# A change to a kernel

A Trainium2 kernel in raw Bass. Each change is traced through the code before it is run; then its result is given, and at the end why.

## The inputs

From the reference program:

~~~python
D_MODEL = 1024
BATCH = 1
SEQ = 128
DEPTH = 2
DEC_BATCH = 1
DEC_SEQ = 1024
PAST_LEN = 128
GRID_W = 64
Q_BLOCK = 128
ROPE_BASE = 10000.0
EPS = 1e-6
N_MIXERS = 4
GROUP_W = D_MODEL // N_MIXERS
D_MIX = N_MIXERS * GROUP_W
MLA_HEADS = 4
MLA_NOPE = 64
MLA_ROPE = 32
MLA_V = GROUP_W // MLA_HEADS
MLA_Q_RANK = D_MODEL // 4
MLA_KV_RANK = D_MODEL // 8
GQA_HEADS = 4
GQA_KV_HEADS = 2
GQA_HD = GROUP_W // GQA_HEADS
DIFF_HEADS = 4
DIFF_VD = GROUP_W // DIFF_HEADS
DIFF_HD = DIFF_VD // 2
HY_W = GROUP_W
HY_ORDER = 2
HY_CONV = 3
HY_EMB = 33
HY_BANDS = (HY_EMB - 1) // 2
HY_FFN = 64
HY_DECAY_MIN = 3.07
HY_DECAY_MAX = 15.35
SPLIT_SIZES = (MLA_Q_RANK, MLA_KV_RANK, MLA_ROPE, GROUP_W,
               GQA_HEADS * GQA_HD, GQA_KV_HEADS * GQA_HD, GQA_KV_HEADS * GQA_HD, GROUP_W,
               DIFF_HEADS * 2 * DIFF_HD, DIFF_HEADS * 2 * DIFF_HD, DIFF_HEADS * DIFF_VD, GROUP_W,
               3 * HY_W, GROUP_W)
P_IN = sum(SPLIT_SIZES)
~~~

The reference program's inputs, by name, type and shape:

~~~text
x_prompt: float32 [1, 128, 1024]
x_sample: float32 [1, 1024, 1024]
cache_mla_ckv: float32 [1, 2, 128, 128]
cache_mla_krope: float32 [1, 2, 128, 32]
cache_gqa_k: float32 [1, 2, 128, 2, 64]
cache_gqa_v: float32 [1, 2, 128, 2, 64]
cache_diff_k: float32 [1, 2, 128, 4, 64]
cache_diff_v: float32 [1, 2, 128, 4, 64]
c: float32 [1, 1024]
c_ctx: float32 [1024]
norm_pre: float32 [2, 1024]
norm_post: float32 [2, 1024]
ada_w: float32 [2, 1024, 3072]
ada_b: float32 [2, 3072]
w_in: float32 [2, 1024, 3488]
w_out: float32 [2, 1024, 1024]
mla_q_norm: float32 [2, 256]
mla_wq_b: float32 [2, 256, 384]
mla_kv_norm: float32 [2, 128]
mla_wkv_b: float32 [2, 128, 512]
gqa_q_norm: float32 [2, 64]
gqa_k_norm: float32 [2, 64]
diff_lq1: float32 [2, 32]
diff_lk1: float32 [2, 32]
diff_lq2: float32 [2, 32]
diff_lk2: float32 [2, 32]
diff_subln: float32 [2, 64]
hy_conv_w: float32 [2, 3, 768]
hy_conv_b: float32 [2, 768]
hy_fw1: float32 [2, 33, 64]
hy_fb1: float32 [2, 64]
hy_fw2: float32 [2, 64, 64]
hy_fb2: float32 [2, 64]
hy_fw3: float32 [2, 64, 1024]
hy_freq: float32 [2, 2, 64]
hy_decay: float32 [2, 256]
hy_bias: float32 [2, 2, 256]
~~~

## The kernel

This version passes the check below. Parts that the changes do not touch are left out, as marked.

~~~python
import math
from contextlib import ExitStack
import concourse.bass as bass
import numpy as np
from concourse import mybir
F32 = mybir.dt.float32
F32R = mybir.dt.float32r
ACT = mybir.ActivationFunctionType
ALU = mybir.AluOpType
AX = mybir.AxisListType
P = 128
D = 1024
# ... lines 13 to 15 left out
TT = NT + 1
TOK = TT * P
CACHE, PROMPT = NT, NT + 1
NKEY = NT + 2
GW = 256
# ... lines 21 to 23 left out
CHUNKS = {"hy0": (2464, 512), "hy1": (2976, 512), "mla": (0, 416), "mla_gate": (416, 256),
# ... lines 25 to 27 left out
LAST_JOB = {**{("ada", j): ("ada", j) for j in range(6)},
            ("hy0", 0): ("u", 3, 2), ("hy1", 0): ("gate", "hy", NT),
            ("mla", 0): ("proj", "mla", NT), ("mla_gate", 0): ("gate", "mla", 1, 2),
            ("gqa", 0): ("proj", "gqa", NT), ("gqa_gate", 0): ("gate", "gqa", 1, 2),
            ("diff", 0): ("proj", "diff1", NT), ("diff_vg", 0): ("gate", "diff", 1, 2)}
PARTS = ((0, 512), (512, 512), (1024, 128))
# ... lines 34 to 45 left out
A_HBIAS, A_DECAY = HT + 8320, HT + 8832
# ... lines 47 to 63 left out
QA = FREE
KA = QA + 4 * TOK
VV = KA + 4 * NKEY * P
KB = VV + NKEY * GW
PT = KB + 4 * NKEY * P
SLOTS = {"mla": PT, "gqa": KB, "diff0": KB, "diff1": KB}
PROB = {"mla": PT + 4 * 1152, "gqa": KB + 8 * 1152, "diff0": PT, "diff1": PT}
DD = PT + 5 * 1152
DQ, RS, RB, ROPE_DIFF = DD + GW, DD + 2 * GW, DD + 3 * GW, DD + 4 * GW
# ... lines 73 to 76 left out
TH = {"mla": GATE_T, "gqa": PT + 5504, "diff": KB + 4 * 1152}
# ... lines 78 to 94 left out
STAGES = ["filter", "norm", "hyena_in", "hyena", "mla", "gqa", "diff0", "diff1", "out"]
PAIRS = {"mla": ((0, 1), (2, 3)), "gqa": ((0, 1), (2, 3)), "diff0": ((0, 1),), "diff1": ((0, 1),)}
DK = {"mla": 96, "gqa": 64, "diff0": 32, "diff1": 32}
OUT_TILE = {"mla": 0, "gqa": 2, "diff0": 4, "diff1": 5, "hy": 6}
MAPS = {"mla": 1, "gqa": 1, "diff0": 2, "diff1": 2}
NSLOT = {"mla": 4, "gqa": 8, "diff0": 4, "diff1": 4}
QUERY_TILES = [(0, 1), (2, 3), (4, 5), (6, 7), (NT,)]
BLOCKS = {g: [(tiles, p) for tiles in QUERY_TILES for p in range(len(PAIRS[g]))] for g in PAIRS}
UNITS = {g: [(n, i, ti) for n, (tiles, p) in enumerate(BLOCKS[g]) for i in range(2) for ti in range(len(tiles))]
# ... lines 104 to 111 left out
def key_tiles(grp, n):
    return (PROMPT,) if BLOCKS[grp][n][0] == (NT,) else tuple(range(TT))
# ... lines 114 to 116 left out
    return sum(pieces(grp, x) for x in range(u)) + j
def piece_engine(grp, u, j):
    if MAPS[grp] == 2:
        return "scalar"
# ... lines 121 to 130 stand in the diff
def fills(grp, g):
    if grp == "diff0" and g < 5:
        return [("v", t) for t in ((0, 1), (2, 3), (4, 5), (6,), (7,))[g]]
    if MAPS[grp] == 2:
        return {9: [("gate", 1, slice(0, 4)), ("gate", 1, slice(4, KD))], 13: [("gate", 2, slice(0, KD))]}.get(g, [])
    return []
# ... lines 137 to 142 left out
class Signals:
# ... lines 144 to 160 left out
    def up(self, name, key=None, n=1):
        s = self.raw(name)
        self.count[name] += n
        self.mark[name, key] = self.count[name]
        return s, n
    def now(self, name):
        return self.raw(name), self.count[name]
    def at(self, name, key=None):
        return self.raw(name), (self.known[1][name, key] if self.known else 1)
    def all(self, name):
        return self.raw(name), (self.known[0][name] if self.known else 1)
class Banks:
    def __init__(self, signals, known):
        self.s, self.known = signals, known
        self.filled, self.drains, self.last, self.jobs = {}, {}, {}, {}
        self.turn = 0
    def next(self):
        self.turn += 1
        return [self.turn % 8]
    def side(self):
        self.turn += 1
        return [6 + self.turn % 2]
    def front(self):
        self.turn += 1
        return [self.turn % 6]
    def claim(self, job, banks, drains=1):
# ... lines 187 to 194 left out
        return [(self.s.raw(f"bank{b}_drained"), v) for b, v in sorted(found)]
    def settled(self):
        return [(self.s.raw(f"bank{b}_drained"), v) for b, v in sorted(set(self.last.values()))]
    def bank(self, job):
        return self.known[2][job][0] if self.known else 0
    def done(self, job):
        return self.s.up(f"bank{self.jobs[job][0]}_filled", job)
    def full(self, job):
        return self.s.raw(f"bank{self.bank(job)}_filled"), (self.known[2][job][1] if self.known else 1)
    def drained(self, job):
        return self.s.up(f"bank{self.bank(job)}_drained", job)
    def emptied(self, job):
        return self.s.raw(f"bank{self.bank(job)}_drained"), (self.known[2][job][2] if self.known else 1)
def program(nc, I, outs, known=None):
    with ExitStack() as ctx:
        ctx.enter_context(nc.allow_non_contiguous_dma(reason="a few short parameter columns"))
        S = Signals(nc, ctx, known)
# ... lines 212 to 215 left out
        R = nc.alloc_sbuf_tensor_at("arena", [P, NARENA], F32, offset=arena_offset)
# ... lines 217 to 219 left out
        q_parts = rounded("q_parts", QA, 4 * TOK)[:, :].rearrange("p (h n) -> p h n", h=4)
        k_parts = rounded("k_parts", KA, 4 * NKEY * P)[:, :].rearrange("p (h n) -> p h n", h=4)
# ... lines 222 to 224 left out
        def at(off, *shape, parts=P, base=0):
            v = R[base:base + parts, off:off + int(np.prod(shape))]
            if len(shape) == 1:
                return v
            g = "abcd"[:len(shape)]
            return v.rearrange(f"p ({' '.join(g)}) -> p {' '.join(g)}", **dict(zip(g, shape)))
# ... lines 231 to 243 left out
        halves = sb("halves", [P, P])
        eps = sb("eps", [P, 1])
        gcol = sb("gcol", [P, 1])
        psum = ctx.enter_context(nc.psum_tensor("psum", [P, 8 * 512], F32))
        bank = [psum[:, 512 * i:512 * (i + 1)] for i in range(8)]
        def B(job, n=512, parts=P):
            return bank[K.bank(job)][0:parts, 0:n]
# ... lines 251 to 254 left out
        def rows(t):
            return slice(t, NT * P, NT) if t < NT else slice(NT * P, TOK)
# ... lines 257 to 269 left out
        def _(sp):
# ... lines 271 to 276 left out
            sp.dma_start(halves[:, :], I["halves"]).then_inc(S.raw("constants"), 16)
            sp.dma_start(negt[:, :], I["negt"]).then_inc(S.raw("constants"), 16)
            sp.dma_start(xs[0], I["x"]).then_inc(S.raw("x_copied"), 16)
            with sp.Fori(0, DEPTH) as l:
# ... lines 281 to 284 left out
                turn = [0]
                def chunk():
                    name, j = c = STREAM[turn[0]]
                    if turn[0] >= 2:
                        sp.wait_ge(*K.full(LAST_JOB[STREAM[turn[0] - 2]]))
                    turn[0] += 1
# ... lines 291 to 328 left out
                for s in range(2):
                    for half in range(2):
                        sp.wait_ge(*K.emptied(("gate_row", s, half)))
# ... lines 332 to 352 left out
                sp.wait_ge(*S.at("state_ready", "mla"))
                sp.dma_start(outs["new_mla_ckv"][0][bass.ds(l, 1)].rearrange("o p n -> (o p) n"),
                             at(CKVOUT, P)).then_inc(*S.up("state_stored", ("mla", 0), 16))
                sp.dma_start(outs["new_mla_krope"][0][bass.ds(l, 1)].rearrange("o p n -> (o p) n"),
                             at(ZB + 384, 32)).then_inc(*S.up("state_stored", "mla", 16))
# ... lines 358 to 412 left out
                for name in ("x_stored0", "x_stored1", "x_stored2", "state_stored", "values_stored"):
                    sp.wait_ge(*S.all(name))
# ... lines 415 to 422 left out
        def _(pe):
# ... lines 424 to 427 left out
            def mm(out, lhsT, rhs, start=True, stop=True):
                return nc.tensor.matmul(out, lhsT, rhs, start=start, stop=stop)
# ... lines 430 to 434 left out
            with pe.Fori(0, DEPTH) as l:
# ... lines 436 to 453 left out
                for i, (c, n) in enumerate(PARTS):
                    ps = claim(("f2", i), K.next())
                    mm(ps[0:64, 0:n], at(A_FW + 64, 64, parts=64), at(F_ARG + c, n, parts=64)
# ... lines 457 to 462 left out
                for o in (1, 0):
                    for t in range(TT):
                        ps = claim(("f3", o, t), K.next())
                        mm(ps[:, :], at(F_ARG + t * P, P, parts=64), at(A_FW3 + o * 512, 512, parts=64)
# ... lines 467 to 471 left out
                    for a0 in range(4):
# ... lines 473 to 475 left out
                        for p in range(2):
                            ps = claim(("FE", o, a0, p), K.next())
                            for ri in range(2):
                                terms = [(a, 0) for a in (a0, a0 + 4)] + [(a, 1 + ri) for a in (back, back + 4)]
                                for i, (a, kind) in enumerate(terms):
                                    last = mm(ps[:, ri * GW:(ri + 1) * GW], tf[:, 2 * a + p, ri, :],
# ... lines 482 to 484 left out
                    for ri in range(2):
                        for i, kind in enumerate((0, 1 + ri)):
                            last = mm(ps[:, ri * GW:(ri + 1) * GW], tf[:, 0, ri, :], eo[:, NT, kind, :], i == 0, i == 1)
# ... lines 488 to 494 left out
                for m in range(2 * KD):
                    last = mm(ps[:, 2 * m:2 * m + 2], mod[:, m * P:(m + 1) * P], sel[:, :, 0])
                last.then_inc(*K.done(("modT",)))
                for s in range(2):
                    for half in range(2):
                        pe.wait_ge(*K.emptied(("ada", 4 + half)))
                        ps = claim(("gate_row", s, half), K.next())
                        mm(ps[:, :], sel[:, s, :], mod[:, 2 * D + half * 512:2 * D + (half + 1) * 512]
                           ).then_inc(*K.done(("gate_row", s, half)))
                stage_end(pe)
                for t in range(TT):
                    pe.wait_ge(*S.at("x_normed", t))
                    for half in range(2):
                        ps = claim(("xT", t, half), K.next())
                        for k in range(4):
                            last = flip(ps[:, k * P:(k + 1) * P], at(XN + (t % 4) * D + (half * 4 + k) * P, P))
                        last.then_inc(*K.done(("xT", t, half)))
# ... lines 512 to 520 left out
                for f in range(6):
                    c = "hy0" if f < 4 else "hy1"
                    weights(c)
                    for i, (tok, n) in enumerate(PARTS):
                        ps = claim(("u", f, i), K.next())
                        for k in range(KD):
                            last = mm(ps[:, 0:n], W[:, SLOT[c, 0], k, (f % 4) * P:(f % 4 + 1) * P],
# ... lines 528 to 531 left out
                def project(grp, kind, t, c, c0, n, drains=1):
                    job = (kind, grp, t)
                    ps = claim(job, K.next(), drains)
                    for k in range(KD):
                        last = mm(ps[:, 0:n], hT[:, k, t * P:(t + 1) * P], W[:, SLOT[c, 0], k, c0:c0 + n],
                                  k == 0, k == KD - 1)
                    last.then_inc(*K.done(job))
                def gate(grp, c, c0, f, i, banks, ks=slice(0, KD)):
                    weights(c)
                    tok, n = PARTS[i]
                    ps = claim(("gate", grp, f, i), banks) if ks.start == 0 else bank[banks[0]]
                    for k in range(KD)[ks]:
                        last = mm(ps[:, 0:n], W[:, SLOT[c, 0], k, c0 + f * P:c0 + (f + 1) * P],
                                  hT[:, k, tok:tok + n], k == 0, k == KD - 1)
                    if ks.stop == KD:
                        last.then_inc(*K.done(("gate", grp, f, i)))
                def diff_values(t, banks):
                    weights("diff_vg")
                    ps = claim(("v", "diff", t), banks)
                    for k in range(KD):
                        last = mm(ps[:, 0:GW], hT[:, k, t * P:(t + 1) * P], W[:, SLOT["diff_vg", 0], k, 0:GW],
# ... lines 553 to 559 left out
                for o in range(2):
                    for a0 in range(4):
# ... lines 562 to 564 left out
                        for p in range(2):
                            ps = claim(("Z", o, a0, p), K.next())
                            for ri in range(2):
                                for i, a in enumerate((a0, a0 + 4)):
                                    last = mm(ps[:, ri * GW:(ri + 1) * GW], tf[:, 2 * a + p, ri, :],
# ... lines 570 to 574 left out
                    for ri in range(2):
                        last = mm(ps[:, ri * GW:(ri + 1) * GW], tf[:, 0, ri, :], zv[:, NT, 2, :])
# ... lines 577 to 581 left out
                    else:
                        for f in range(2):
                            for i in range(3):
                                gate("mla", "mla_gate", 0, f, i, K.next())
# ... lines 586 to 588 left out
                    for i in range(4):
                        ps = claim(("Y", o, i), K.next())
                        for a in (2 * i, 2 * i + 1):
                            terms = [(p, ri) for p in range(2) for ri in range(2)]
                            for n, (p, ri) in enumerate(terms):
                                last = mm(ps[:, (a % 2) * GW:(a % 2 + 1) * GW], ti[:, 2 * a + p, ri, :],
# ... lines 595 to 598 left out
                    for ri in range(2):
                        last = mm(ps[:, 0:GW], ti[:, 0, ri, :], at(B3 + 4096 + ri * GW, GW), ri == 0, ri == 1)
# ... lines 601 to 610 left out
                def attention(grp):
                    units, diff = UNITS[grp], MAPS[grp] == 2
                    steps = tail_step(grp)
                    turned_by = {}
                    for u in range(len(units)):
                        for j in range(pieces(grp, u)):
                            turned_by[piece_number(grp, u, j)] = f"turned_{piece_engine(grp, u, j)}"
                    side = {}
                    def take_bank(b, released):
# ... lines 620 to 634 stand in the diff
                                mm(out, q_parts[0:96, m, qs], k_low[0:96, m, ks], False, False)
# ... lines 636 to 642 stand in the diff
                                last.then_inc(*S.up("scores", (grp, x)))
                    def turn(u, j):
                        n = units[u][0]
                        if not 0 <= j < pieces(grp, u):
                            return
                        number = piece_number(grp, u, j)
                        if j == 0:
                            pe.wait_ge(*S.at("mixed" if diff else "exps", (grp, u)))
                        kts = key_tiles(grp, n)[4 * j:4 * j + 4]
                        b, buf = turn_bank(grp, u, j), PROB[grp] + (u % 3) * 1152
                        take_bank(b, S.at(turned_by[number], (grp, number)))
# ... lines 654 to 666 stand in the diff
                                    own = [(u, j) for u in range(u0, u1 + 1) for j in range(pieces(grp, u))
                                           if piece_engine(grp, u, j) == eng]
                                    if own:
                                        pe.wait_ge(*S.at(f"turned_{eng}", (grp, piece_number(grp, *own[-1]))))
                            for i in range(2):
                                s0 = slot(grp, u0) + 2 * i
                                prob = at(SLOTS[grp], NSLOT[grp], TT, P)[:, s0:s0 + len(tiles), kts.index(kt), :]
                                vc = 64 * (PAIRS[grp][p][i] + (2 * int(grp[4]) if diff else 0)) if grp != "gqa" else 64 * p
                                for w in range(2):
# ... lines 676 to 684 stand in the diff
                            for ti in range(nt):
                                c = 56 + 4 * (n % 2) + nt * i + ti
                                last = mm(bank[7][64 * i:64 * i + 64, GW + ti * P:GW + (ti + 1) * P],
                                          st[:, c:c + 1].to_broadcast([P, 64]), ident[:, :])
                        last.then_inc(*S.up("sums_spread", (grp, n)))
# ... lines 690 to 696 stand in the diff
                            diff_values(job[1], [7])
                            return
                        part, ks = job[1:]
                        if ks.start == 0:
                            take_bank(7, K.emptied(("gate", "diff", int(grp[4]), part)))
# ... lines 702 to 733 stand in the diff
                                    head_squares(n)
                def mla_latent(t):
                    pe.wait_ge(*S.at("latent", t))
                    ps = claim(("cT", t), K.next())
# ... lines 738 to 743 left out
                def mla_expand(t):
                    pe.wait_ge(*K.emptied(("cT", t)))
                    if t < TT:
                        ps = claim(("q", t), K.next())
                        for k in range(2):
                            last = mm(ps[:, 0:384], at(CT + k * P, P), at(WQB + k * 384, 384), k == 0, k == 1)
                        last.then_inc(*K.done(("q", t)))
                    ps = claim(("kv", t), K.next())
                    mm(ps[:, :], at(CT + 2 * P, P), at(WKVB, 512)).then_inc(*K.done(("kv", t)))
# ... lines 753 to 765 left out
                weights("mla")
                for i in range(TT + 3):
                    if 1 <= i <= TT + 1:
                        mla_latent(i - 1)
                    if i < TT:
                        project("mla", "proj", i, "mla", 0, 416)
# ... lines 772 to 779 left out
                attention("mla")
# ... lines 781 to 796 left out
                for grp in ("gqa", "diff0", "diff1"):
# ... lines 798 to 800 left out
                    for i in range(TT + 1):
                        if i < TT and grp == "gqa":
                            project(grp, "proj", i, grp, 0, 512)
                        elif i < TT:
                            ps = claim(("proj", grp, i), K.next())
                            for k in range(KD):
                                w = W[:, SLOT["diff", 0], k, :].rearrange("p (a b n) -> p a b n", a=2, b=2)
                                last = mm(ps[:, 0:256], hT[:, k, i * P:(i + 1) * P], w[:, :, int(grp[4]), :],
# ... lines 809 to 828 left out
                for half in range(2):
                    weights("out", half)
                for t in range(TT):
                    for half in range(2):
                        ps = claim(("y", t, half), K.next())
                        for k in range(KD):
                            last = mm(ps[:, :], oT[:, k, t * P:(t + 1) * P], W[:, half, k, :], k == 0, k == KD - 1)
                        last.then_inc(*K.done(("y", t, half)))
# ... lines 837 to 839 left out
        def _(act):
            def link(ins):
                ins.then_inc(*S.up("scalar_step"))
                act.wait_ge(*S.now("scalar_step"))
            act.wait_ge(S.raw("constants"), 16 * N_CONST)
            nc.scalar.activation(csil[:, :, :], craw[:, :, :], ACT.Tanh, scale=0.5).then_inc(S.raw("silu_ready"), 1)
            act.wait_ge(S.raw("ones_set"), 1)
            with act.Fori(0, DEPTH) as l:
                act.wait_ge(*S.at("filter_params"))
                link(nc.scalar.activation(at(A_DECAY, GW), at(A_DECAY, GW), ACT.Abs))
                for t in range(TT):
                    nc.scalar.activation(at(A_DEC + t * GW, GW), at(A_DECAY, GW), ACT.Exp, scale=negt[:, t:t + 1]
# ... lines 852 to 870 left out
                for t in range(TT + 2):
# ... lines 872 to 877 left out
                    if t >= 2:
                        job, s = ("xT", t - 2, 0), int(t - 2 == NT)
                        act.wait_ge(*K.full(job))
                        for k in range(4):
                            last = nc.scalar.activation(hT[:, k, (t - 2) * P:(t - 1) * P], B(job)[:, k * P:(k + 1) * P],
                                                        ACT.Identity, scale=mcol[:, KD + k, s:s + 1],
                                                        bias=mcol[:, k, s:s + 1])
# ... lines 885 to 887 left out
                for f in range(6):
# ... lines 889 to 899 left out
                    nc.scalar.activation(at(CU + (f % 2) * TOK, D), at(u + P, D), ACT.Identity,
                                         scale=hcw[:, f, 1:2], bias=hcw[:, f, 3:4])
                    nc.scalar.activation(at(CU + (f % 2) * TOK + D, P), at(u + 10 * P + 1, P), ACT.Identity,
                                         scale=hcw[:, f, 1:2], bias=hcw[:, f, 3:4]).then_inc(*S.up("middle_tap", f))
# ... lines 904 to 910 left out
                def half_tanh(grp, t, c0=0):
# ... lines 912 to 915 left out
                    nc.scalar.activation(at(GATE_T + (t % 2) * GW, GW), B(job)[:, c0:c0 + GW], ACT.Tanh, scale=0.5
                                         ).then_inc(*S.up("half_tanh", (grp, t)))
                def gate_tanh(grp, f, i, order):
                    job, n, turn = ("gate", grp, f, i), PARTS[i][1], order.index((f, i))
                    act.wait_ge(*K.full(job))
                    if turn >= 2:
                        act.wait_ge(*K.emptied(("gate", grp, *order[turn - 2])))
                    if turn >= 1 and grp == "diff":
                        act.wait_ge(*K.emptied(("gate", grp, *order[turn - 1])))
                    nc.scalar.activation(at(TH[grp] + (turn % 2 if grp != "diff" else 0) * 512, n), B(job, n), ACT.Tanh,
                                         scale=0.5).then_inc(*S.up("half_tanh", (grp, f, i)))
# ... lines 927 to 934 left out
                for o in range(2):
# ... lines 936 to 943 left out
                    if o:
                        for f, i in six:
                            gate_tanh("mla", f, i, six)
# ... lines 947 to 957 left out
                def attention(grp):
                    units, diff = UNITS[grp], MAPS[grp] == 2
                    def exps(u, m):
                        n, i, ti = units[u]
                        x = MAPS[grp] * u + m
                        parts = chunks(BLOCKS[grp][n][0][ti])
# ... lines 964 to 974 left out
                        nc.scalar.activation(at(buf, nk, w),
                                             psum[:, 512 * b0:512 * (b0 + nk)].rearrange("p (c n) -> p c n", c=nk)[:, :, 0:w],
                                             ACT.Exp, bias=st[:, 16 + x % 4:17 + x % 4],
                                             accum_out=st[:, total:total + 1]).then_inc(*S.up("exps", (grp, x)))
                    def take(u, j):
                        if not (0 <= u < len(units) and j < pieces(grp, u) and piece_engine(grp, u, j) == "scalar"):
                            return
                        n, number = units[u][0], piece_number(grp, u, j)
                        nk, b = len(key_tiles(grp, n)[4 * j:4 * j + 4]), turn_bank(grp, u, j)
                        if j == 0 or not diff:
                            back = NSLOT[grp] // 4
                            if n >= back:
                                act.wait_ge(*S.at("values", (grp, n - back)))
                        act.wait_ge(*S.at("turned", (grp, number)))
                        nc.scalar.copy(at(SLOTS[grp] + slot(grp, u) * 1152 + 512 * j, nk * P), bank[b][:, 0:nk * P]
                                       ).then_inc(*S.up("turned_scalar", (grp, number)))
# ... lines 991 to 997 stand in the diff
                        act.wait_ge(*S.at("sums_spread", (grp, n)))
                        nc.scalar.copy(at(RB, nq), bank[7][:, GW:GW + nq]).then_inc(*S.up("spread_out", (grp, n)))
                    def filled(job):
# ... lines 1001 to 1003 left out
                            f = int(grp[4])
                            gate_tanh("diff", f, job[1], [(f, i) for i in range(3)])
                            nc.scalar.preload_act_table_set("natural_log_exp_and_others")
# ... lines 1007 to 1012 stand in the diff
                        if fill:
                            filled(fill[0])
# ... lines 1015 to 1029 stand in the diff
                    nc.scalar.copy(at(VV + key_tile(t) * GW, GW), B(job, GW)).then_inc(*K.drained(job))
                for i in range(TT + 3):
                    if i < TT:
                        job, z = ("proj", "mla", i), ZB + (i % 2) * WC
# ... lines 1034 to 1044 left out
                    if 2 <= i <= TT + 1:
                        job, t = ("qT", i - 2), i - 2
                        if t < TT:
# ... lines 1048 to 1050 left out
                            nc.scalar.mul(q_parts[0:96, :, t * P:(t + 1) * P],
                                          B(job, parts=96).rearrange("p (h n) -> p h n", h=MLA_HEADS),
                                          DK["mla"] ** -0.5).then_inc(*S.up("q_high", t))
                    if 1 <= i <= TT + 1:
# ... lines 1055 to 1065 left out
                        kt = CACHE if t == TT else key_tile(t)
                        kv = B(job).rearrange("p (h n) -> p h n", h=MLA_HEADS)
                        nc.scalar.copy(at(VV + kt * GW, MLA_HEADS, 64), kv[:, :, 64:128])
                        nc.scalar.copy(at(QS + 384, MLA_HEADS, 96)[:, :, 0:64], kv[:, :, 0:64]).then_inc(*K.drained(job))
                    if 2 <= i <= TT + 2:
                        job, t = ("kT", i - 2), i - 2
                        kt = CACHE if t == TT else key_tile(t)
                        act.wait_ge(*K.full(job))
                        nc.scalar.copy(k_parts[0:96, :, kt * P:(kt + 1) * P],
                                       B(job, parts=96).rearrange("p (h n) -> p h n", h=MLA_HEADS)
                                       ).then_inc(*S.up("k_high", t))
                act.wait_ge(*S.at("state_stored", "mla"))
                attention("mla")
                stage_end(act)
                for grp in ("gqa", "diff0", "diff1"):
                    rows, pn = (128, 512) if grp == "gqa" else (96, 256)
                    def parts_turned(t):
                        if t < TT:
                            job = ("qT", grp, t)
                            act.wait_ge(*K.full(job))
                            nc.scalar.copy(q_parts[0:rows, :, t * P:(t + 1) * P],
                                           B(job, parts=rows).rearrange("p (a n) -> p a n", a=4)).then_inc(*K.drained(job))
                        job, kt = ("kT", grp, t), CACHE if t == TT else key_tile(t)
                        act.wait_ge(*K.full(job))
                        if grp == "gqa":
                            ps = B(job).rearrange("p (a b n) -> p a b n", a=2, b=2)
                            kp = k_parts[:, :, kt * P:(kt + 1) * P].rearrange("p (a b) n -> p a b n", a=2)
                            nc.scalar.copy(kp[:, :, 0, :], ps[:, :, 0, :])
                            nc.scalar.copy(kp[0:64, :, 1, :], ps[0:64, :, 1, :]).then_inc(*K.drained(job))
                        else:
                            nc.scalar.copy(k_parts[0:96, :, kt * P:(kt + 1) * P],
# ... lines 1097 to 1126 left out
                for t in range(TT):
                    for half in range(2):
                        job = ("y", t, half)
                        act.wait_ge(*K.full(job))
                        if t + half >= 1:
                            act.wait_ge(*S.at("out_squares", (t, 0) if half else (t - 1, 1)))
                        if t >= 2:
                            act.wait_ge(*K.emptied(("y", t - 2, 1)))
                        nc.scalar.activation(at(YN + 2 * D, 512), B(job), ACT.Square,
                                             accum_out=st[:, 8 * (t % 2) + half:8 * (t % 2) + half + 1]
                                             ).then_inc(*S.up("out_squares", (t, half)))
# ... lines 1138 to 1140 left out
        def _(v):
            def link(ins, name="vector_step", key=None):
                ins.then_inc(*S.up(name, key))
                v.wait_ge(*S.now(name))
            def tt(out, a, b, op):
                return nc.vector.tensor_tensor(out, a, b, op)
# ... lines 1147 to 1157 left out
            with v.Fori(0, DEPTH) as l:
# ... lines 1159 to 1191 left out
                for o in (1, 0):
# ... lines 1193 to 1210 left out
                    bias = at(A_HBIAS + o * GW, GW)
# ... lines 1212 to 1279 left out
                def gate_finish(grp, f, i, order, dst):
                    job, (tok, n), turn = ("gate", grp, f, i), PARTS[i], order.index((f, i))
                    v.wait_ge(*S.at("half_tanh", (grp, f, i)))
                    nc.vector.scalar_tensor_tensor(at(dst + f * TOK + tok, n),
                                                   at(TH[grp] + (turn % 2 if grp != "diff" else 0) * 512, n), 1.0,
# ... lines 1285 to 1292 left out
                for o in range(2):
# ... lines 1294 to 1305 left out
                    def finish_gates(t0, t1):
                        if o == 1:
                            for f, i in six[t0 * 2 // 3:t1 * 2 // 3]:
                                gate_finish("mla", f, i, six, SG_MLA)
# ... lines 1310 to 1315 left out
                    h4 = slice(0, 4)
# ... lines 1317 to 1358 left out
                def attention(grp):
                    units, diff = UNITS[grp], MAPS[grp] == 2
                    tile0 = OUT_TILE[grp]
                    def maxima(u, m):
                        n, i, ti = units[u]
                        x = MAPS[grp] * u + m
                        parts = chunks(BLOCKS[grp][n][0][ti])
                        nk, w, b0 = len(parts), parts[0][1], 3 * (x % 2)
                        v.wait_ge(*S.at("scores", (grp, x)))
# ... lines 1368 to 1370 left out
                    def take(u, j):
                        if not (0 <= u < len(units) and j < pieces(grp, u) and piece_engine(grp, u, j) == "vector"):
                            return
                        n, number = units[u][0], piece_number(grp, u, j)
                        nk, b = len(key_tiles(grp, n)[4 * j:4 * j + 4]), turn_bank(grp, u, j)
                        back = NSLOT[grp] // 4
                        if n >= back:
                            v.wait_ge(*S.at("values", (grp, n - back)))
                        v.wait_ge(*S.at("turned", (grp, number)))
                        nc.vector.tensor_copy(at(SLOTS[grp] + slot(grp, u) * 1152 + 512 * j, nk * P), bank[b][:, 0:nk * P]
                                              ).then_inc(*S.up("turned_vector", (grp, number)))
                    def mix(u):
                        if not (diff and 0 <= u < len(units)):
                            return
                        w = P * len(key_tiles(grp, units[u][0]))
# ... lines 1386 to 1391 left out
                    def inverse_sums(n):
                        u0, u1 = first_unit(grp, n), last_unit(grp, n)
                        k, c, r = u1 - u0 + 1, 24 + u0 % 16, 56 + 4 * (n % 2)
# ... lines 1395 to 1398 left out
                    def finish(n):
                        tiles, p = BLOCKS[grp][n]
                        q0, nq = tiles[0] * P, P * len(tiles)
                        O, R = bank[7][:, 0:nq], bank[7][:, GW:GW + nq]
                        out = oT[:, tile0 + p, q0:q0 + nq]
                        v.wait_ge(*S.at("sums_spread", (grp, n)))
# ... lines 1405 to 1414 stand in the diff
                        q0, nq = tiles[0] * P, P * len(tiles)
                        out = oT[:, tile0, q0:q0 + nq]
# ... lines 1417 to 1427 stand in the diff
                            if job[0] == "gate" and job[2].stop == KD:
                                f = int(grp[4])
                                gate_finish("diff", f, job[1], [(f, i) for i in range(3)], OT + 4 * TOK)
# ... lines 1431 to 1439 stand in the diff
                def latent_turned(t):
                    job = ("cT", t)
                    v.wait_ge(*K.full(job))
# ... lines 1443 to 1451 left out
                for i in range(TT + 3):
                    if 1 <= i <= TT:
                        latent_turned(i - 1)
                    if i < TT:
# ... lines 1456 to 1463 left out
                        else:
                            tt(at(CKVOUT, P), at(z + GW, P), at(KVGAIN, P), ALU.mult).then_inc(*S.up("state_ready", "mla"))
# ... lines 1466 to 1469 left out
                    if 2 <= i <= TT + 2:
                        t = i - 2
                        job = ("kT", t)
                        kt = CACHE if t == TT else key_tile(t)
                        if t < TT:
                            v.wait_ge(*S.at("q_high", t))
                            q = slice(t * P, (t + 1) * P)
                            nc.vector.scalar_tensor_tensor(
                                q_low[0:96, :, q], B(("qT", t), parts=96).rearrange("p (h n) -> p h n", h=MLA_HEADS),
                                DK["mla"] ** -0.5, q_parts[0:96, :, q].bitcast(F32), ALU.mult, ALU.subtract
                            ).then_inc(*K.drained(("qT", t)))
                        v.wait_ge(*S.at("k_high", t))
                        ks = slice(kt * P, (kt + 1) * P)
                        tt(k_low[0:96, :, ks], B(job, parts=96).rearrange("p (h n) -> p h n", h=MLA_HEADS),
                           k_parts[0:96, :, ks].bitcast(F32), ALU.subtract).then_inc(*K.drained(job))
# ... lines 1485 to 1491 left out
                attention("mla")
                stage_end(v)
                def split(grp, t, x, q, k):
# ... lines 1495 to 1507 left out
                    scale = DK[grp] ** -0.5
                    if q is not None:
                        nc.vector.tensor_scalar(qh, q, scale, None, ALU.mult)
                        if grp != "gqa":
                            nc.vector.tensor_scalar(qd[:, :, 2, :], q, scale, None, ALU.mult)
                    nc.vector.tensor_copy(kd[:, :, 1, :], k)
                    link(nc.vector.tensor_copy(kd[:, :, 0, :], k))
                    if q is not None:
                        nc.vector.scalar_tensor_tensor(ql, q, scale, qh.bitcast(F32), ALU.mult, ALU.subtract)
                    tt(kd[:, :, 2, :], k, kd[:, :, 0, :].bitcast(F32), ALU.subtract).then_inc(*S.up("split", (grp, t)))
                for grp, nh, n in (("gqa", 6, 64), ("diff0", 8, 32), ("diff1", 8, 32)):
                    if grp != "diff1":
                        v.wait_ge(*S.at(f"{grp[:4]}_params"))
                    if grp == "diff0":
# ... lines 1522 to 1525 left out
                        link(nc.vector.tensor_scalar(gcol[:, :], gcol[:, :], lamv[:, 5:6], 0.5, ALU.mult, ALU.mult))
                    for i in range(TT + 1):
                        if i == TT:
# ... lines 1529 to 1531 left out
                            continue
# ... lines 1533 to 1543 left out
                        nq = 4
                        split(grp, i, z, at(z, nq, n), at(z + nq * n, nh - nq, n))
# ... lines 1546 to 1560 left out
                for t in range(TT):
# ... lines 1562 to 1568 left out
                    for half in range(2):
                        job = ("y", t, half)
                        nc.vector.scalar_tensor_tensor(at(YN + (t % 2) * D + half * 512, 512), B(job), st[:, c + 2:c + 3],
                                                       at(GR + s * D + half * 512, 512), ALU.mult, ALU.mult
# ... lines 1573 to 1576 left out
        def _(pool):
            def link(ins, name="pool_step", key=None):
                ins.then_inc(*S.up(name, key))
                pool.wait_ge(*S.now(name))
            def tt(out, a, b, op):
                return nc.gpsimd.tensor_tensor(out, a, b, op)
# ... lines 1583 to 1587 left out
            nc.gpsimd.memset(eps[:, :], EPS).then_inc(S.raw("ones_set"), 1)
            with pool.Fori(0, DEPTH) as l:
# ... lines 1590 to 1620 left out
                for half in range(2):
                    u = U0 + half * UW
# ... lines 1623 to 1633 left out
                for o in range(2):
# ... lines 1635 to 1642 left out
                    h4 = slice(4, 8)
# ... lines 1644 to 1653 left out
                for t in range(TT + 1):
# ... lines 1655 to 1658 left out
                    elif t == NT:
                        pool.wait_ge(*K.emptied(("proj", "mla", t)))
                    if t >= 1:
                        pool.wait_ge(*K.full(("kT", t - 1)))
                    src = at(CROPE, 32) if t == TT else at(ZB + (t % 2) * WC + 384, 32)
# ... lines 1664 to 1669 stand in the diff
                for grp in ("diff0", "diff1"):
                    stage_end(pool)
                for t in range(TT):
# ... lines 1673 to 1681 left out
def tables():
# ... lines 1683 to 1717 left out
    halves = np.kron(np.eye(2, dtype=f), np.ones((64, 64), f))
    lam = np.array([[0.8 - 0.6 * math.exp(-0.3 * i), 1.0 - (0.8 - 0.6 * math.exp(-0.3 * i))] for i in range(DEPTH)], f)
    return {"rope": rope, "feats": ft.astype(f), "negt": negt.astype(f), "sel": sel,
            "tab_f": tab.reshape(P, -1).astype(f), "tab_i": inv.reshape(P, -1).astype(f),
            "ident": np.eye(P, dtype=f), "lam_init": lam, "halves": halves}
# ... lines 1723 to 1750 left out
~~~

## The check

Each version is built for the chip and then run in the instruction-level simulator with its race detector on. The run must end, and the outputs must be finite and agree with the reference within bounds. A version can fail by a data race, a semaphore race, a deadlock, NaN or inf, wrong values, a read of memory that it has not written, or a refusal by the build. The simulator fills memory that was never written with NaN and refuses most reads of bytes that still belong to an earlier tile.

## Change 1, to the kernel above

~~~diff
--- before.py
+++ after.py
@@ -121,10 +121,14 @@
     return ("scalar", "vector", "scalar")[j]
 def values_step(grp, n):
     return last_unit(grp, n) + 3
+def due(grp, g):
+    return [n for n in range(len(BLOCKS[grp])) if g == values_step(grp, n)]
 def turn_bank(grp, u, j):
-    if MAPS[grp] == 2 or u + 2 in [values_step(grp, n) for n in range(len(BLOCKS[grp]))]:
+    if due(grp, u + 2):
+        return 7 if grp == "mla" and j == 1 else 6
+    if fills(grp, u + 2):
         return 6
-    return 6 + j % 2
+    return 7 if j == 0 else 6
 def slot(grp, u):
     n, i, ti = UNITS[grp][u]
     return (n % 2) * 4 * (NSLOT[grp] == 8) + 2 * i + ti
@@ -620,15 +624,17 @@
                         if b in side:
                             pe.wait_ge(*side[b])
                         side[b] = released
-                    def scores(u, s):
+                    def scores(u, s, half=None):
                         n, i, ti = units[u]
                         tiles, p = BLOCKS[grp][n]
                         t, m = tiles[ti], 2 * i + s if diff else PAIRS[grp][p][i]
                         x = MAPS[grp] * u + s
                         qs, parts = slice(t * P, (t + 1) * P), chunks(t)
-                        if x >= 2:
+                        if x >= 2 and half != 1:
                             pe.wait_ge(*S.at("exps", (grp, x - 2)))
                         for j, (c, w) in enumerate(parts):
+                            if half is not None and (j > 0) != half:
+                                continue
                             out, ks = bank[3 * (x % 2) + j][:, 0:w], slice(c, c + w)
                             if grp == "mla":
                                 mm(out, q_parts[0:96, m, qs], k_parts[0:96, m, ks], True, False)
@@ -636,7 +642,7 @@
                                 last = mm(out, q_low[0:96, m, qs], k_parts[0:96, m, ks], False, True)
                             elif grp == "gqa":
                                 mm(out, q_parts[:, m, qs], k_parts[:, m - m % 2, ks], True, False)
-                                last = mm(out, q_parts[0:64, m, qs], k_parts[0:64, m - m % 2 + 1, ks], False, True)
+                                last = mm(out, q_parts[:, m, qs], k_parts[:, m - m % 2 + 1, ks], False, True)
                             else:
                                 last = mm(out, q_parts[0:96, m, qs], k_parts[0:96, m, ks])
                             if j == len(parts) - 1:
@@ -654,13 +660,13 @@
                         for a in range(len(kts)):
                             last = flip(bank[b][:, a * P:(a + 1) * P], at(buf + (4 * j + a) * P, P))
                         last.then_inc(*S.up("turned", (grp, number)))
-                    def values(n, some):
+                    def values(n):
                         kts, u0, u1 = key_tiles(grp, n), first_unit(grp, n), last_unit(grp, n)
                         tiles, p = BLOCKS[grp][n]
                         nq = P * len(tiles)
-                        for kt in kts[some]:
+                        for kt in kts:
                             if kt == kts[0]:
-                                take_bank(7, S.at("finished", (grp, n)))
+                                take_bank(7, S.at("read_out", (grp, n)))
                                 if grp == "diff0":
                                     pe.wait_ge(*K.emptied(("v", "diff", NT - 1)))
                                 for eng in ("scalar", "vector"):
@@ -676,9 +682,8 @@
                                     row0 = 64 * i + 32 * w
                                     last = mm(bank[7][row0:row0 + 32, 0:nq].rearrange("p (a n) -> p a n", n=P),
                                               at(VV + kt * GW + vc + 32 * w, 32), prob, kt == kts[0], kt == kts[-1])
-                        if kts[-1] in kts[some]:
-                            last.then_inc(*S.up("values", (grp, n)))
-                            spread_sums(n, u0, len(tiles))
+                        last.then_inc(*S.up("values", (grp, n)))
+                        spread_sums(n, u0, len(tiles))
                     def spread_sums(n, u0, nt):
                         pe.wait_ge(*S.at("inverse_sums", (grp, n)))
                         for i in range(2):
@@ -690,7 +695,8 @@
                     def head_squares(n):
                         nq = P * len(BLOCKS[grp][n][0])
                         pe.wait_ge(*S.at("head_squares", (grp, n)))
-                        mm(bank[7][:, 0:nq], halves[:, :], at(DQ, nq)).then_inc(*S.up("squares_summed", (grp, n)))
+                        take_bank(6, S.at("head_roots", (grp, n)))
+                        mm(bank[6][:, 0:nq], halves[:, :], at(DQ, nq)).then_inc(*S.up("squares_summed", (grp, n)))
                     def run_fill(job):
                         if job[0] == "v":
                             take_bank(7, K.emptied(("v", "diff", job[1])))
@@ -702,32 +708,32 @@
                         gate("diff", "diff_vg", GW, int(grp[4]), part, [7], ks)
                     for w in K.settled():
                         pe.wait_ge(*w)
+                    if grp == "gqa":
+                        pe.wait_ge(*S.all("low_half_cleared"))
                     for g in range(steps):
-                        new, old = g < len(units), 0 <= g - 2 < len(units)
-                        due = [n for n in range(len(BLOCKS[grp])) if g == values_step(grp, n)]
                         fill = fills(grp, g)
-                        if new:
-                            scores(g, 0)
-                        for n in due:
-                            values(n, slice(0, 3) if NSLOT[grp] == 8 else slice(0, TT))
-                        if old:
-                            turn(g - 2, 0)
+                        if g < len(units):
+                            scores(g, 0, 0)
+                        if 0 <= g - 3 < len(units):
+                            turn(g - 3, 2)
+                        if g < len(units):
+                            scores(g, 0, 1)
                         if fill:
                             run_fill(fill[0])
-                        for n in due:
-                            if NSLOT[grp] == 8:
-                                values(n, slice(3, 6))
-                        if new and diff:
+                        if diff and g < len(units):
                             scores(g, 1)
-                        if old:
-                            turn(g - 2, 1)
-                        for n in due:
-                            if NSLOT[grp] == 8:
-                                values(n, slice(6, 9))
-                        if old:
-                            turn(g - 2, 2)
+                        if NSLOT[grp] == 4:
+                            for n in due(grp, g):
+                                values(n)
+                        if 0 <= g - 2 < len(units):
+                            turn(g - 2, 0)
+                        if NSLOT[grp] == 8:
+                            for n in due(grp, g):
+                                values(n)
                         if fill[1:]:
                             run_fill(fill[1])
+                        if 0 <= g - 2 < len(units):
+                            turn(g - 2, 1)
                         if diff:
                             for n in range(len(BLOCKS[grp])):
                                 if g == values_step(grp, n) + 1:
@@ -991,7 +997,7 @@
                     def head_roots(n):
                         nq = P * len(BLOCKS[grp][n][0])
                         act.wait_ge(*S.at("squares_summed", (grp, n)))
-                        link(nc.scalar.activation(at(RS, nq), bank[7][:, 0:nq], ACT.Ln, scale=1.0 / 64, bias=eps[:, :]))
+                        link(nc.scalar.activation(at(RS, nq), bank[6][:, 0:nq], ACT.Ln, scale=1.0 / 64, bias=eps[:, :]))
                         nc.scalar.activation(at(RS, nq), at(RS, nq), ACT.Exp, scale=-0.5).then_inc(*S.up("head_roots", (grp, n)))
                     def spread_out(n):
                         nq = P * len(BLOCKS[grp][n][0])
@@ -1007,6 +1013,7 @@
                     nc.scalar.preload_act_table_set("natural_log_exp_and_others")
                     for g in range(tail_step(grp)):
                         fill = fills(grp, g)
+                        take(g - 3, 2)
                         take(g - 2, 0)
                         if g < len(units):
                             exps(g, 0)
@@ -1015,15 +1022,13 @@
                         take(g - 2, 1)
                         if diff and g < len(units):
                             exps(g, 1)
-                        take(g - 2, 2)
                         if fill[1:]:
                             filled(fill[1])
                         if diff:
-                            for n in range(len(BLOCKS[grp])):
-                                if g == values_step(grp, n):
-                                    spread_out(n)
-                                if g == values_step(grp, n) + 2:
-                                    head_roots(n)
+                            for n in due(grp, g):
+                                spread_out(n)
+                            for n in due(grp, g - 1):
+                                head_roots(n)
                 def keep_values(t):
                     job = ("v", "diff", t)
                     act.wait_ge(*K.full(job))
@@ -1405,10 +1410,12 @@
                         if not diff:
                             link(tt(at(OE, nq), O, out, ALU.mult))
                             nc.vector.scalar_tensor_tensor(out, at(OE, nq), 0.5, R, ALU.mult, ALU.mult
-                                                           ).then_inc(*S.up("finished", (grp, n)))
+                                                           ).then_inc(*S.up("read_out", (grp, n)))
                             return
                         v.wait_ge(*S.at("spread_out", (grp, n)))
-                        link(tt(at(DD, nq), O, at(RB, nq), ALU.mult))
+                        if n >= 1:
+                            v.wait_ge(*S.at("normed", (grp, n - 1)))
+                        link(tt(at(DD, nq), O, at(RB, nq), ALU.mult), "read_out", (grp, n))
                         tt(at(DQ, nq), at(DD, nq), at(DD, nq), ALU.mult).then_inc(*S.up("head_squares", (grp, n)))
                     def head_norm(n):
                         tiles, p = BLOCKS[grp][n]
@@ -1417,11 +1424,14 @@
                         v.wait_ge(*S.at("head_roots", (grp, n)))
                         link(tt(at(DD, nq), at(DD, nq), at(RS, nq), ALU.mult))
                         nc.vector.scalar_tensor_tensor(out, at(DD, nq), gcol[:, :], out, ALU.mult, ALU.mult
-                                                       ).then_inc(*S.up("finished", (grp, n)))
+                                                       ).then_inc(*S.up("normed", (grp, n)))
                     for g in range(tail_step(grp)):
                         if g < len(units):
                             for m in range(MAPS[grp]):
                                 maxima(g, m)
+                        if not diff:
+                            for n in due(grp, g):
+                                finish(n)
                         take(g - 2, 1)
                         mix(g - 1)
                         for job in fills(grp, g):
@@ -1431,9 +1441,9 @@
                         for n in range(len(BLOCKS[grp])):
                             if g == last_unit(grp, n) + 1:
                                 inverse_sums(n)
-                            if g == values_step(grp, n):
+                            if diff and n in due(grp, g):
                                 finish(n)
-                            if diff and g == values_step(grp, n) + 2:
+                            if diff and n in due(grp, g - 2):
                                 head_norm(n)
                 v.wait_ge(*S.at("mla_params"))
                 v.wait_ge(*S.at("mla_gains"))
@@ -1664,6 +1674,8 @@
                     nc.gpsimd.tensor_copy(at(QS + 384, MLA_HEADS, 96)[:, :, 64:96],
                                           src.unsqueeze(1).to_broadcast([P, MLA_HEADS, 32])).then_inc(*S.up("k_rope_spread", t))
                 stage_end(pool)
+                for half in (1, 3):
+                    link(nc.gpsimd.memset(k_parts[64:128, half, :].bitcast(F32), 0.0), "low_half_cleared")
                 for t in range(TT):
                     inverse_root(("heads", t), st[:, 8 * (t % 2):8 * (t % 2) + 6])
                 stage_end(pool)
~~~

### Trace

1. Hunks in order.
- `due` is added. `turn_bank` now gives 6 on due steps (7 for mla j=1), 6 on fill steps, otherwise 7 for j=0 and 6 for j=1 and 2.
- `scores` gains `half`; the gqa second product grows from 64 to 128 rows.
- `values` is no longer sliced, and bank 7 is released by `read_out`.
- `head_squares` moves to bank 6, released by `head_roots`.
- PE order changes: `turn(.,2)` comes one step later, and gqa waits for `low_half_cleared`.
- ACT: `Ln` reads bank 6, `take(g-3,2)` leads the step, `head_roots` is one step earlier.
- Vector: `read_out` and `normed` replace `finished`, a `normed` wait is added, and the non-diff `finish` moves ahead of `take`.
- Pool: two memsets of `k_parts[64:128, 1 and 3]`.

2. Does the split of `scores` lose or double a product? The skip is `(j > 0) != half`. Half 0 keeps j=0, half 1 keeps j>0. With three parts the increment sits at j=2, in half 1. If tile NT has one part, half 0 does j=0 and increments, and half 1 does nothing. The wait on `exps` x-2 is in half 0, ahead of both. One increment per x remains. The turn in between writes bank 6, while scores write banks 0 to 5, so no accumulation group is disturbed.

3. Units. mla and gqa have ten blocks; last units are 3, 7, ..., 31, 33, 35, and due steps are 6, 10, ..., 34, 36, 38. Diff has five blocks; last units are 3, 7, 11, 15, 17, and due steps are 6, 10, 14, 18, 20. Pieces j=0,1 of u turn at step u+2, j=2 at u+3. At due step 6, `turn(3, 2)` is issued before `values(0)`, so its piece exists in time. `turned` still increments in piece order: (u,1), (u,2), (u+1,0).

4. Is a probability buffer overwritten while the late turn reads it? The buffer is `(u % 3) * 1152`, so `exps(6)` reuses unit 3's. `turn(3,2)` is now at step 6. ACT step 6 begins with `take(3, 2)`, and its `act.wait_ge(*S.at("turned", (grp, number)))` comes before `exps(6, 0)`. `piece_engine` gives "scalar" for j=2 in every group, so ACT always holds that wait. Pieces 0 and 1 precede it on PE, and the Trainium skill (TensorE page) states that matmuls complete in program order. A unit with one piece is taken on ACT earlier.

5. mla banks at due step 6. `turn(3,2)` takes 6 after vector's `take(3,1)` of step 5. `values(0)` takes 7 after ACT's `take(3,0)`, then waits for turned_scalar through (3,2) and for turned_vector through (3,1). `spread_sums` waits for `inverse_sums(0)`, issued by vector at step 4. `turn(4,0)` takes 6 after `take(3,2)`; `turn(4,1)` takes 7 and waits for `read_out(0)`. Can vector give it? `finish(0)` now stands before `take(4,1)`, so vector is not stuck on `turned` first. ACT `take(4,0)` waits for `values(0)`, which PE issues before the turn. No cycle.

6. gqa at step 6: `turn(4,0)` on 6, `values(0)` on 7, `turn(4,1)` on 6 after ACT's `take(4,0)`. That take is in block 1 and `back` is 2, so it has no `values` wait. At step 7 `turn(5,0)` takes 7 after `read_out(0)`, which vector issues in step 6. At the end, step 35, `turn(33,0)` takes 7 after `read_out(7)`; step 38 runs `values(9)`. This closes.

7. Diff fills. At g=2, fill[0] takes 7, `turn(0,0)` is on 6 since `fills(grp, 2)` is non-empty, fill[1] waits for fill[0] emptied by ACT after `exps(2,0)`, then `turn(0,1)` on 6 waits for `take(0,0)`. ACT does `take(0,0)`, `exps(2,0)`, filled, `take(0,1)`, and nothing up to filled needs fill[1]. At g=9 the two gate halves keep bank 7 open from fill[0] to fill[1]; `turn(6,2)` and `turn(7,0)` are on 6. `values(1)` at 10 waits for that gate emptied, which vector does in step 9.

8. Diff head. At step 7 `head_squares(0)` takes 6 after `take(5,1)`. It is released by `head_roots`, on the Exp behind the linked Ln, the only reader of bank 6. ACT's `head_roots(0)` is at the end of step 7, matching PE's position. `turn(5,2)` at step 8 waits for it, and ACT reaches it without needing step 8 of PE. Does early `read_out` free bank 7 too soon? ACT's copy of columns from GW is awaited through `spread_out`, and the product reading O carries `read_out`. Both readers are done.

9. DD, DQ, RS, RB. The tight case is step 20: due block 4, and `head_norm(3)` since due(18) holds 3. Vector's loop reaches n=3 first, so `normed(3)` precedes the wait inside `finish(4)`; the reverse order would hang, but it does not occur. DD is then free. RS: `head_roots(4)` follows `squares_summed(4)`, which follows `finish(4)` and so `normed(3)`. DQ was read before `head_roots(3)`, which precedes `normed(3)`. RB: `spread_out(4)` follows `values(4)`, whose bank-7 chain passes through `turn(17,0)` waiting for `read_out(3)`. All are ordered by semaphores. The last `head_norm` stays at step 22, as before.

10. gqa widened product. Right rows 64 to 127 of slots 1 and 3: ACT writes only `kp[0:64, :, 1, :]`, and the memsets write 64:128 over all columns. `q_parts` has rows=128 copied for all four heads, so the extra rows contribute finite times zero. `link` counts `low_half_cleared` to 2, and PE waits on `S.all`, which is 2, before the first score. Only Pool increments it. ACT's writes at slots 0 and 2, or rows 0:64, are disjoint. The memset follows Pool's `stage_end`, the separator between mla's readers and gqa's writers; its body is left out. Diff groups rewrite rows 0:96 after a further stage end.

11. Legality: the memset is on SBUF, starts at partition 64, and writes fp32 zero, an exact value in any rounding. Whether the builder objects to an unrounded producer is not printed, and the Trainium skill does not say. `bitcast(F32)` views of `k_parts` are already used as inputs. Other users of the old name `finished` would sit in lines left out; the printed ones are all renamed.

12. Weighing. Every changed bank handover has a release wait, and the orders on PE, ACT and vector show no cycle at first, middle or last steps. The riskiest new access is `exps(g)` overwriting the buffer that `turn(g-3,2)` reads in the same step; `take(g - 3, 2)` at the head of the ACT step closes it. The forecast is a pass, with residual risk in the memset's view and in the unseen stage barrier.

Verdict before the run: it passes the check (chance of passing: 82 in 100).

### Result

The version passed the check. It also gave the right result on a Trainium2 chip.

## Why change 1 passed

A near version failed with a data race:

~~~text
RaceCondition: Single-core race (core 0)
WRITE(arena_49) without proper synchronization with prior op READ(arena_49) which is DVE instruction #986, but this WRITE is only synchronized with DVE instructions through #985.
[cut]
~~~

From that version to this one:

~~~diff
--- before.py
+++ after.py
@@ -1414,4 +1414,6 @@
                             return
                         v.wait_ge(*S.at("spread_out", (grp, n)))
+                        if n >= 1:
+                            v.wait_ge(*S.at("normed", (grp, n - 1)))
                         link(tt(at(DD, nq), O, at(RB, nq), ALU.mult), "read_out", (grp, n))
                         tt(at(DQ, nq), at(DD, nq), at(DD, nq), ALU.mult).then_inc(*S.up("head_squares", (grp, n)))
@@ -1422,5 +1424,6 @@
                         v.wait_ge(*S.at("head_roots", (grp, n)))
                         link(tt(at(DD, nq), at(DD, nq), at(RS, nq), ALU.mult))
-                        nc.vector.scalar_tensor_tensor(out, at(DD, nq), gcol[:, :], out, ALU.mult, ALU.mult)
+                        nc.vector.scalar_tensor_tensor(out, at(DD, nq), gcol[:, :], out, ALU.mult, ALU.mult
+                                                       ).then_inc(*S.up("normed", (grp, n)))
                     for g in range(tail_step(grp)):
                         if g < len(units):
~~~

The tightest place is the vector queue at diff step 20. Blocks 3 and 4 are due at 18 and 20, so `head_norm(3)` runs in that step and `finish(4)` directly after it. `head_norm(3)` ends with a `scalar_tensor_tensor` that reads `at(DD, nq)`; `finish(4)` then overwrites DD. The near version had neither the increment of `normed` nor the wait on it. Its waits on `sums_spread` and `spread_out` no longer imply that this read is done, because bank 7 is now released by `read_out`, which fires before `head_norm`.

The message fits: a WRITE to arena_49 ordered with DVE only through #985, while the READ is #986. Likely #985 is the linked multiply by RS, #986 the final product, and the WRITE the DD product of `finish(4)`; the message names no buffer. The two hunks put the increment on that reader and make the writer wait for it.

In the kernel before change 1, bank 7 was released by `finished`, raised on this same final product. `values(4)` needed it, so `sums_spread` carried the order. The rule that a write after a read of the same bytes on VectorE still needs synchronization comes from the message. The Trainium skill (VectorE page) measures same-engine read-after-write, not this write after read. The near version on a chip: not run.

The trace in hindsight. Step 9 decided it: it picked step 20, put `head_norm(3)` before `finish(4)` on the vector queue, and closed DD with the `normed` wait. Recounted: diff due steps 6, 10, 14, 18, 20; `head_norm(3)` at 20 and the last at 22; `turn(17,0)` on bank 7 at step 19, waiting for `read_out(3)`.

Step 12 ranked the probability buffer as the riskiest access, while the near run shows DD was the one that broke. Step 2 leaned on the left-out `chunks`, step 4 on the left-out lines of `exps`, step 7 on parts of the fill code, and step 10 on `stage_end`. The pass settles step 11's doubts: the build accepts the memset view, and no left-out user of `finished` broke.

To carry over. When a release semaphore is moved to an earlier instruction, list every buffer that the old, later signal also protected through other engines' waits, including reads and writes on the same VectorE queue, and check that each still has a wait.
